# A change to a kernel

A Trainium2 kernel in raw Bass for eight cores. Each change is traced through the code before it is run; then its result is given, and at the end why.

## The inputs

From the reference program:

~~~python
D_MODEL = 1024
BATCH = 1
SEQ = 1024
DEPTH = 1
PLE_DIM = 256
HG_WIDTH = 512
HG_HEADS = 4
HG_DK = HG_WIDTH // HG_HEADS
HG_CHUNK = 64
AT_WIDTH = D_MODEL - HG_WIDTH
AT_HEAD_DIM = 64
AT_Q_HEADS = AT_WIDTH // AT_HEAD_DIM
AT_KV_HEADS = 2
AT_GROUP = AT_Q_HEADS // AT_KV_HEADS
WINDOW = 128
D_FF = 2816
CONV_W = 3
EPS = 1e-6
MASK_VALUE = -1e30
LB_FLOOR = 1e-30
SPLIT_SIZES = [HG_WIDTH, HG_WIDTH, HG_WIDTH, HG_WIDTH, AT_WIDTH,
               AT_KV_HEADS * AT_HEAD_DIM, AT_KV_HEADS * AT_HEAD_DIM]
IN_WIDTH = sum(SPLIT_SIZES)
kernel_name = "hymba_style_hgrn2_swa_sink_convffn_ple"
_drawn_inputs = setup_inputs
def setup_inputs(seed: int = 0) -> dict:
    key = jax.random.key(seed)
    ks = jax.random.split(key, 20)
    f32 = jnp.float32
    nrm = lambda k, shape, s: jax.random.normal(k, shape, f32) * s
    res_scale = (2.0 * DEPTH) ** -0.5
    return {
        "x": nrm(ks[0], (BATCH, SEQ, D_MODEL), 1.0),
        "p": nrm(ks[1], (DEPTH, BATCH, SEQ, PLE_DIM), 1.0),
        "g_mix": 1.0 + nrm(ks[2], (DEPTH, D_MODEL), 0.02),
        "w_in": nrm(ks[3], (DEPTH, D_MODEL, IN_WIDTH), D_MODEL ** -0.5),
        "lb_logits": nrm(ks[4], (DEPTH, HG_WIDTH), 0.1),
        "hg_norm_g": 1.0 + nrm(ks[5], (DEPTH, HG_WIDTH), 0.02),
        "attn_sinks": nrm(ks[6], (DEPTH, AT_Q_HEADS), 0.5),
        "w_out": nrm(ks[7], (DEPTH, D_MODEL, D_MODEL), D_MODEL ** -0.5 * res_scale),
        "g_ffn": 1.0 + nrm(ks[8], (DEPTH, D_MODEL), 0.02),
        "w_up": nrm(ks[9], (DEPTH, D_MODEL, 2 * D_FF), D_MODEL ** -0.5),
        "conv_w": nrm(ks[10], (DEPTH, CONV_W, D_FF), CONV_W ** -0.5),
        "conv_b": nrm(ks[11], (DEPTH, D_FF), 0.01),
        "w_down": nrm(ks[12], (DEPTH, D_FF, D_MODEL), D_FF ** -0.5 * res_scale),
        "g_ple": 1.0 + nrm(ks[13], (DEPTH, D_MODEL), 0.02),
        "w_ple_gate": nrm(ks[14], (DEPTH, D_MODEL, D_MODEL), D_MODEL ** -0.5),
        "w_ple_up": nrm(ks[15], (DEPTH, PLE_DIM, D_MODEL), PLE_DIM ** -0.5 * res_scale),
        "g_final": 1.0 + nrm(ks[16], (D_MODEL,), 0.02),
    }
def setup_inputs(seed=0):
    import zlib
    import numpy as np
    out = dict(_drawn_inputs(seed))
    spreads = {}
    factors = {'g_mix': 8.0,
     'hg_norm_g': 28.605,
     'attn_sinks': 200.0,
     'g_ffn': 5.658,
     'conv_b': 33.57,
     'g_ple': 200.0,
     'g_final': 23.358,
     'w_ple_gate': 9.067}
    for name, (base, spread) in spreads.items():
        noise = np.random.default_rng([zlib.crc32(name.encode()), seed]).standard_normal(out[name].shape)
        drawn = base * np.exp(spread * noise) if base else spread * noise
        out[name] = __import__('jax').numpy.asarray(drawn.astype(out[name].dtype))
    for name, factor in factors.items():
        out[name] = (out[name] * factor).astype(out[name].dtype)
    return out
~~~

## The kernel

This version passes the check below. Parts that the changes do not touch are left out, as marked.

~~~python
from contextlib import ExitStack
import numpy as np
import concourse.bass as bass
import concourse.mybir as mybir
F32 = mybir.dt.float32
F32R = mybir.dt.float32r
BF16 = mybir.dt.bfloat16
U16 = mybir.dt.uint16
ALU = mybir.AluOpType
ACT = mybir.ActivationFunctionType
AX = mybir.AxisListType
NCORES = 8
P = 128
S = 1024
D = 1024
OWN = S // NCORES
HALO = 2
OH = OWN + HALO
KEYS = OWN + P + 2
KT = D // P
NT = S // P
HH = 4
HW = HH * P
QH, KVH, DH = 8, 2, 64
GR = QH // KVH
F = 2816
FT = F // P
PD = 256
PK = PD // P
EPS = 1e-6
MASK_VALUE = -1e30
LB_FLOOR = 1e-30
LEVELS = 7
HALF = 512
G_MIX, G_FFN, G_PLE = 0, KT, 2 * KT
CONV_W = 3 * KT
CONV_B = CONV_W + 3 * FT
LB = CONV_B + FT
HGG = LB + HH
NVEC = HGG + HH
UNIT = 1024
SLOTS = 11
SPLIT_SLOTS = 4
GT_FROM, GT_EVERY = 2, 2
UP_LEAD = 4
GATE_LEAD = 3
EARLY_DOWN = 4
LAST_DOWN = FT - 4
WARM = 8
# ... lines 50 to 64 left out
def gate_tile(i):
    n, odd = divmod(i - GT_FROM, GT_EVERY)
    return n if not odd and 0 <= n < KT else None
UNITS = unit_order()
AT = {u: i for i, u in enumerate(UNITS)}
SPLIT = {u: i for i, u in enumerate([u for u in UNITS if u[0] in "VKZE"] + [("D", i) for i in range(FT)])}
WHOLE = {u: i for i, u in enumerate(u for u in UNITS if u[0] in "QAGOUW")}
def trunk_kernel(nc, srcs, vecs_d, masks_d, level_mask_d, sink_d, sink_halo_d, pT_d, g_final_d, out_d):
    ctx = ExitStack()
    with ctx:
        def sb(scope, name, shape, dt=F32):
            return scope.enter_context(nc.sbuf_tensor(name, shape, dt))
        def sem(name):
            return ctx.enter_context(nc.semaphore(name))
        ident = sb(ctx, "ident", [P, P])
        ident_b = sb(ctx, "ident_b", [P, P], BF16)
        ones = sb(ctx, "ones", [P, P])
# ... lines 82 to 97 left out
        fk_last = sb(ctx, "fk_last", [P, 2, HH])
# ... lines 99 to 112 left out
            v_tok = sb(scope, "v_tok", [P, NT, HW])
# ... lines 114 to 119 left out
        with ExitStack() as scope:
            R = sb(scope, "R", [P, S])
# ... lines 122 to 160 left out
                q_all = sb(inner, "q_all", [P, HH, OH])
                Ql = sb(inner, "Ql", [P, HH, P + 2])
                attT = sb(inner, "attT", [P, HW])
                S2 = sb(inner, "S2", [P, HW])
                S1 = sb(inner, "S1", [P, HW])
                probsT = sb(inner, "probsT", [P, QH, 2 * P + HALO])
                osq = sb(inner, "osq", [P, HH, OH])
                aq_halo = sb(inner, "aq_halo", [P, GR * HALO])
# ... lines 169 to 173 left out
                zg = sb(inner, "zg", [P, HH, OH])
                sg = sb(inner, "sg", [P, HH, OH])
                o_sb = sb(inner, "o_sb", [P, HH, OH])
                o_col = sb(inner, "o_col", [P, 2, HH])
# ... lines 178 to 185 left out
            k_row = sb(scope, "k_row", [1, HW])
            aqT = sb(scope, "aqT", [P, GR, OH])
# ... lines 188 to 201 left out
        B = [ctx.enter_context(nc.psum_tensor(f"B{n}", [P, HALF], F32)) for n in range(8)]
        FIRST = (("V", 0), ("x", 0))
        FIRST_TILES = 2
        def piece(kind, n):
            cut = UNIT // 2 if kind == "V" else FIRST_TILES * P
            return slice(0, cut) if n == 0 else slice(cut, UNIT)
# ... lines 208 to 223 left out
        def slot(unit):
            if unit[0] == "D" and unit[1] < EARLY_DOWN:
                return wd_early[:, unit[1], :]
            return ring[:, AT[unit] % SLOTS, :]
        def arrived(eng, unit):
            if unit not in AT:
                eng.wait_ge(s["early_down_in"], 16 * EARLY_DOWN)
                return
            if unit in FIRST:
                eng.wait_ge(s["first_" + unit[0].lower()], 16)
            eng.wait_ge(slot_in[AT[unit] % SLOTS], 16 * (AT[unit] // SLOTS) + 16)
        def freed(eng, unit):
            kind, n = unit
            if kind == "x":
                eng.wait_ge(s["u_lo"], n + 1)
                eng.wait_ge(s["squared"], n + 1)
                eng.wait_ge(s["x_kept"], n + 1)
            elif unit in SPLIT:
                eng.wait_ge(s["w_lo"], SPLIT[unit] + 1)
            else:
                eng.wait_ge(s["whole_used"], WHOLE[unit] + 1)
        def early_down(sp, ns):
            for n in ns:
                sp.dma_start(slot(("D", n)), srcs["D"][n]).then_inc(s["early_down_in"], 16)
        def gate_weights(sp, ns):
            for n in ns:
                sp.dma_start(gt_raw[:, n, :], srcs["T"][n]).then_inc(s["gate_w_in"], 16)
        def turned(k):
            return B[(6, 7, 3, 0)[k // 2]][:, P * (k % 2):P * (k % 2) + P]
        def parts(unit):
            return sp_hi[:, SPLIT[unit] % SPLIT_SLOTS, :], sp_lo[:, SPLIT[unit] % SPLIT_SLOTS, :]
        def vec(at, n=0):
            return vecs[:, at + n:at + n + 1]
        def halves(n):
            return slice(HALF * n, HALF * n + HALF)
        def pair(n):
            return B[n][:, 0:2 * OH].rearrange("p (a c) -> p a c", a=2)
        def head(j, g):
            return 4 * (j // 2) + 2 * g + j % 2
        def low(t, b):
            return t.rearrange("p (c two r) -> p c two r", two=2, r=b)[:, :, 0, :]
        def high(t, b):
            return t.rearrange("p (c two r) -> p c two r", two=2, r=b)[:, :, 1, :]
        def total(l):
            if l == 0:
                return f_own[:, :, :].rearrange("p a c -> p (a c)")
            at = sum(HW >> m for m in range(1, l))
            return totals[:, at:at + (HW >> l)]
        SCORE_BANK = (6, 7, 1, 0)
        A_BANK, B_BANK = (3, 6, 7), (4, 5, 2)
        OUT_BANK = (6, 7, 4, 5)
        CHUNKS = ((0, 512, 4), (512, 768, 5), (768, 1024, 2))
        STORES = ((0, 320), (320, 640), (640, 1024))
        SETUP_STEPS = 6
        block = ctx.enter_context(nc.Block())
        @block.sync
        def _(sp):
# ... lines 281 to 285 left out
            for i, unit in enumerate(UNITS):
# ... lines 287 to 292 left out
                if unit == ("O", 4):
# ... lines 294 to 298 left out
                    sp.wait_ge(s["scored"], GR)
                    sp.wait_ge(s["halo_out"], 1)
                    gate_weights(sp, (1,))
                elif unit == ("O", 6):
                    sp.wait_ge(s["probs_turned"], GR)
                    sp.wait_ge(s["k_level"], LEVELS - 1)
                    sp.wait_ge(s["q_level"], LEVELS + 1)
                    sp.wait_ge(s["halo_turned"], 1)
                    gate_weights(sp, range(2, 5))
                elif unit == ("O", 7):
                    sp.wait_ge(s["o_ready"], 2)
                    sp.wait_ge(s["attended"], 2)
                    sp.wait_ge(s["o_summed"], 1)
                    early_down(sp, range(2))
                elif unit == ("U", 1):
                    sp.wait_ge(s["y_hg"], 1)
# ... lines 315 to 333 left out
            nc.gpsimd.tensor_copy(ident_b[:, :], ident[:, :]).then_inc(s["setup"], 1)
# ... lines 335 to 356 left out
                nc.gpsimd.tensor_copy(fk_last[:, 1, a:a + 1], Kg[:, P:P + 1]).then_inc(s["own_kept"], 1)
# ... lines 358 to 393 left out
        def _(act):
            act.dma_start(vecs[:, :], vecs_d).then_inc(s["vecs_in"], 16)
            def split_high(unit):
                n = SPLIT[unit]
                arrived(act, unit)
                if n >= SPLIT_SLOTS:
                    act.wait_ge(s["split_used"], n - SPLIT_SLOTS + 1)
                nc.scalar.activation(parts(unit)[0], slot(unit), ACT.Copy).then_inc(s["w_hi"], 1)
# ... lines 402 to 441 left out
            def gates(a):
                act.wait_ge(s["z_ready"], 2 * a + 2)
                if a:
                    act.wait_ge(s["kd_ready"], a)
                    act.wait_ge(s["own_kept"], a)
                nc.scalar.activation(Fg[:, :], Zg[:, :], ACT.Sigmoid).then_inc(s["sig"], 1)
                nc.scalar.activation(Kg[:, :], Zg[:, :], ACT.Sigmoid, scale=-1.0).then_inc(s["sig"], 1)
            def decayed_keys_out(a):
                act.wait_ge(s["kd_turned"], a + 1)
                if a:
                    act.wait_ge(s["state_done"], a)
                nc.scalar.activation(kd_tok[:, 0:HALF], B[0][:, :], ACT.Copy)
                nc.scalar.activation(kd_tok[:, HALF:(NT - 1) * P], B[1][:, 0:(NT - 1) * P - HALF],
                                     ACT.Copy).then_inc(s["kd_out"], 1)
# ... lines 456 to 489 left out
            for h in range(4):
                nc.scalar.activation(probs[:, h, :], probs[:, h, :], ACT.Copy,
                                     scale=sden[:, 4, h:h + 1]).then_inc(s["normed_act"], 1)
            for j in range(0, GR, 2):
                act.wait_ge(s["probs_turned"], j + 1)
                nc.scalar.activation(probsT[:, 2 * j:2 * j + 2, 0:2 * P],
                                     B[SCORE_BANK[j]][:, :].rearrange("p (a c) -> p a c", a=2), ACT.Copy).then_inc(s["probsT_act"], 1)
            act.wait_ge(s["halo_turned"], 1)
            for g in range(KVH):
                own_heads = probsT[:, :, 2 * P:2 * P + HALO].rearrange("p (j g i) t -> p g j i t", g=KVH, i=2)[:, g]
                nc.scalar.activation(own_heads, B[3][:, 400 + 8 * g:408 + 8 * g].rearrange(
                    "p (j i t) -> p j i t", i=2, t=HALO), ACT.Copy)
            nc.scalar.activation(probsT_last[:, :, :].rearrange("p a c -> p (a c)"), B[3][0:1, 416:432],
                                 ACT.Copy).then_inc(s["halo_probsT"], 1)
            for n in range(2):
                act.wait_ge(s["o_ready"], n + 1)
                nc.scalar.activation(osq[:, 2 * n:2 * n + 2, :], pair(4 + n), ACT.Square).then_inc(s["o_squared"], 1)
                nc.scalar.activation(o_sb[:, 2 * n:2 * n + 2, :], pair(4 + n), ACT.Copy).then_inc(s["o_out"], 1)
            for n in range(2):
                act.wait_ge(s["attended"], n + 1)
                nc.scalar.activation(yT[:, HH + 2 * n:HH + 2 * n + 2, :], pair(6 + n), ACT.Copy).then_inc(s["y_att"], 1)
            for n in range(2):
                c = slice(0, 3) if n == 0 else slice(3, HH)
                act.wait_ge(s["zg_ready"], n + 1)
                nc.scalar.activation(sg[:, c, :], zg[:, c, :], ACT.Sigmoid).then_inc(s["sig_g"], 1)
            act.wait_ge(s["split_used"], SPLIT[("E", PK - 1)] + 1)
            for half in range(2):
                nc.scalar.activation(embed[:, halves(half)], B[half][:, :], ACT.Copy).then_inc(s["embed_out"], 1)
            act.dma_start(g_final[:, :], g_final_d.to_broadcast([P, D])).then_inc(s["gain_in"], 16)
            for n in range(KT):
# ... lines 520 to 527 left out
            def gate_high(n):
                act.wait_ge(s["gate_w_in"], 16 * KT)
                act.wait_ge(s["w_lo"], SPLIT[("D", min(n, EARLY_DOWN - 1))] + 1)
                nc.scalar.activation(gt_hi[:, n, :], gt_raw[:, n, :], ACT.Copy).then_inc(s["gate_w_hi"], 1)
# ... lines 532 to 568 left out
        def _(pe):
# ... lines 570 to 620 left out
            def forget(a, within=None):
                n = 4 + 2 * (a % 2)
                if a >= 2:
                    pe.wait_ge(s["z_ready"], 2 * a - 2)
                else:
                    pe.wait_ge(s["v_out_act"], n // 2 + 1)
                    pe.wait_ge(s["v_out_dve"], n // 2 + 1)
                project(("Z", a), [B[n][:, :], B[n + 1][:, :]], [halves(0), halves(1)],
                        within).then_inc(s["split_used"], 1)
            def turn_decayed_keys(a):
                pe.wait_ge(s["kd_ready"], a + 1)
                if a:
                    pe.wait_ge(s["kd_out"], a)
                else:
                    pe.wait_ge(s["keys_out"], 2)
                for t in range(NT - 1):
                    tr = nc.tensor.transpose(B[t // 4][:, P * (t % 4):P * (t % 4) + P],
                                             Zg[:, P * (t + 1):P * (t + 2)], ident[:, :])
                tr.then_inc(s["kd_turned"], 1)
            def state(a):
                pe.wait_ge(s["kd_out"], a + 1)
                for t in range(NT - 1):
                    mm = nc.tensor.matmul(B[2][:, P * a:P * a + P], kd_tok[:, P * t:P * t + P],
                                          v_tok[:, t + 1, P * a:P * a + P], start=(t == 0), stop=(t == NT - 2))
                mm.then_inc(s["state_done"], 1)
            def spread_rstd():
                for half in range(2):
                    pe.wait_ge(s["diag_ready"], half + 1)
                    nc.tensor.matmul(B[2 + half][:, :], ones_r[:, :], dg_hi[:, halves(half)], start=True, stop=False)
                    nc.tensor.matmul(B[2 + half][:, :], ones_r[:, :], dg_lo[:, halves(half)], start=False,
                                     stop=True).then_inc(s["spread"], 1)
# ... lines 652 to 660 left out
            def whole(unit, dst, rhs, ks=range(KT)):
                arrived(pe, unit)
                w = slot(unit)
                for k in ks:
                    mm = nc.tensor.matmul(dst, w[:, P * k:P * k + P], rhs(k), start=(k == 0), stop=(k == KT - 1))
                if k == KT - 1:
                    mm.then_inc(s["whole_used"], 1)
            def own(k):
                return u_own[:, k, :]
# ... lines 670 to 674 left out
                    state(HH - 2)
            turn_decayed_keys(HH - 1)
            pe.wait_ge(s["z_ready"], 2 * HH)
            for n in range(GR):
                whole(("A", n), pair(6 + n // 2)[:, n % 2, :], own)
                if n == 0:
                    state(HH - 1)
                    pe.wait_ge(s["own_kept"], HH)
                    pe.wait_ge(s["av_out"], 1)
                    for a in range(HH):
                        tr = nc.tensor.transpose(B[3][0:1, P * a:P * a + P], fk_last[:, 1, a:a + 1], ident[:, :])
                    tr.then_inc(s["krow_turned"], 1)
            pe.wait_ge(s["krow_out"], 1)
            for a in range(HH):
                c = slice(P * a, P * a + P)
                mm = nc.tensor.matmul(B[3][:, c], k_row[0:1, c], v_tok[0:1, 1, c], start=True, stop=True)
            mm.then_inc(s["rank_one"], 1)
            pe.wait_ge(s["aq_out"], 2)
            pe.wait_ge(s["masks_ready"], 1)
            pe.wait_ge(s["setup"], SETUP_STEPS)
            def score_pair(j):
                if j == 1:
                    pe.wait_ge(s["kd_out"], HH)
                for n in (2 * j, 2 * j + 1):
                    nc.tensor.matmul(B[SCORE_BANK[n]][:, :].rearrange("p (i k) -> p i k", i=2), ident_b[:, :],
                                     masks_b[:, 0:2 * P].unsqueeze(1).to_broadcast([P, 2, 2 * P]), start=True, stop=False)
                for i in range(2):
                    for n in (2 * j, 2 * j + 1):
                        g = n % KVH
                        rows = slice(DH * g, DH * g + DH)
                        mm = nc.tensor.matmul(B[SCORE_BANK[n]][:, 2 * P * i:2 * P * i + 2 * P],
                                              aqT[rows, 2 * j + i, 0:P], akT[rows, 0:2 * P], start=False, stop=(i == 1))
                        if i:
                            mm.then_inc(s["scored"], 1)
            def halo_score(g):
                pe.wait_ge(s["halo_out"], 1)
                pe.wait_ge(s["state_last"], 1)
                if g:
                    pe.wait_ge(s["halo_scored"], g)
                rows = slice(DH * g, DH * g + DH)
                dst = B[3][0:8, (P + 1) * g:(P + 1) * g + P + 1]
                nc.tensor.matmul(dst, aq_halo[rows, :], akT[rows, P:2 * P + 1], start=True, stop=False)
                mm = nc.tensor.matmul(dst, ident_b[0:8, 0:8], masks_b[0:8, 2 * P:3 * P + 1], start=False, stop=True)
                mm.then_inc(s["halo_scored"], 1)
            def level(l):
                bank = 4 + (l + 1) % 2
                if l < 0:
                    pe.wait_ge(s["q_ready"], 2)
                    pe.wait_ge(s["own_kept"], HH)
                else:
                    pe.wait_ge(s["q_level"], l + 1)
                    if l:
                        pe.wait_ge(s["k_level"], l)
                        pe.wait_ge(s["picked"], l)
                for a in range(HH):
                    if l < 0:
                        mm = nc.tensor.matmul(B[bank][:, P * a:P * a + P], k_own[:, a, :], q_all[:, a, 0:P],
                                              start=True, stop=True)
                    else:
                        b = 1 << l
                        mm = nc.tensor.matmul(B[bank][:, 64 * a:64 * a + 64].rearrange("p (c r) -> p c r", r=b),
                                              k_own[:, a, :], low(Ql[:, a, 0:P], b), start=True, stop=True)
                mm.then_inc(s["level_product"], 1)
            def output_gate(n, ks=range(KT)):
                if n == 0:
                    pe.wait_ge(s["state_out"], 1)
                whole(("G", n), B[2][:, OH * n:OH * n + OH] if n < 3 else B[3][:, 0:OH], own, ks)
            def turn_probs(j):
                pe.wait_ge(s["normed_act" if j < 2 else "normed"], 2 * j + 2 if j < 2 else 1)
                for i in range(2):
                    for t in range(2):
                        tr = nc.tensor.transpose(B[SCORE_BANK[j]][:, P * (2 * i + t):P * (2 * i + t) + P],
                                                 probs[:, 2 * j + i, P * t:P * t + P], ident[:, :])
                tr.then_inc(s["probs_turned"], 1)
            level(-1)
            score_pair(0)
            level(0)
            score_pair(1)
            level(1)
            output_gate(0, range(KT // 2))
            level(2)
            output_gate(0, range(KT // 2, KT))
            halo_score(0)
            level(3)
            halo_score(1)
            output_gate(1)
            level(4)
            output_gate(2, range(KT // 2))
            turn_probs(0)
            turn_probs(1)
            level(5)
            turn_probs(2)
            turn_probs(3)
            level(6)
            output_gate(2, range(KT // 2, KT))
            pe.wait_ge(s["halo_normed"], 1)
            for g in range(KVH):
                nc.tensor.transpose(B[3][:, 400 + 8 * g:408 + 8 * g], probs_halo[:, g, 0:P], ident[0:8, 0:8])
                tr = nc.tensor.transpose(B[3][0:1, 416 + 8 * g:424 + 8 * g], probs_halo[:, g, P:P + 1], ident[0:8, 0:8])
            tr.then_inc(s["halo_turned"], 1)
            pe.wait_ge(s["picked"], LEVELS + 1)
            pe.wait_ge(s["q_level"], LEVELS + 1)
            for a in range(HH):
                c = slice(P * a, P * a + P)
                dst = pair(4 + a // 2)[:, a % 2, :]
                nc.tensor.matmul(dst[:, 0:P + 1], S1[:, c], Ql[:, a, 0:P + 1], start=True, stop=False)
                nc.tensor.matmul(dst[:, 0:P], v_tok[:, 0, c], attT[:, c], start=False, stop=True)
                mm = nc.tensor.matmul(dst[:, P + 1:OH], S2[:, c], q_all[:, a, P + 1:OH], start=True, stop=True)
                if a % 2:
                    mm.then_inc(s["o_ready"], 1)
            for n in range(2):
                pe.wait_ge(s["probsT_act"], n + 1)
                pe.wait_ge(s["probsT_dve"], n + 1)
                if n == 0:
                    pe.wait_ge(s["halo_probsT"], 1)
                for i in range(2):
                    for g in range(KVH):
                        rows = slice(DH * g, DH * g + DH)
# ... lines 793 to 801 left out
                                          probsT_last[:, g, 4 * n:4 * n + 4].rearrange("p (i t) -> p i t", t=HALO),
                                          start=False, stop=True)
                mm.then_inc(s["attended"], 1)
            pe.wait_ge(s["zg_ready"], 1)
            for a in range(HH):
                pe.wait_ge(s["o_squared"], a // 2 + 1)
                nc.tensor.matmul(B[2][:, a:a + 1], osq[:, a, 0:P], ones[:, 0:1], start=True, stop=True)
                mm = nc.tensor.matmul(B[2][0:HALO, HH + a:HH + a + 1], osq[:, a, P:OH], ones[:, 0:1], start=True, stop=True)
            mm.then_inc(s["o_summed"], 1)
            output_gate(HH - 1)
            pe.wait_ge(s["probsT_act"], 2)
            pe.wait_ge(s["probsT_dve"], 2)
            pe.wait_ge(s["p_lo"], 1)
            for k in range(PK):
                n = SPLIT[("E", k)]
# ... lines 817 to 830 left out
            def out_part(n, ks):
                for k in ks:
                    mm = nc.tensor.matmul(B[OUT_BANK[n % 4]][:, 0:OH], slot(("O", n))[:, P * k:P * k + P], yT[:, k, :],
                                          start=(k == HH), stop=(k == HH - 1))
                return mm
# ... lines 836 to 863 left out
            def up_b(i):
                unit = ("W", i)
                if i >= 3:
                    pe.wait_ge(s["g_ready"], i - 2)
                elif i == 2:
                    pe.wait_ge(s["R2_ready"], 1)
                else:
                    pe.wait_ge(s["h1_ready"], KT)
                whole(unit, B[B_BANK[i % 3]][:, 0:P], lambda k: u2[:, k, 0:P])
            def turn_h1():
                pe.wait_ge(s["embed_out"], 2)
                for n in range(KT):
                    tr = nc.tensor.transpose(B[n // 4][:, P * (n % 4):P * (n % 4) + P], h1[:, n, 0:P], ident[:, :])
                    if n % 4 == 3:
                        tr.then_inc(s["h1_turned"], 1)
# ... lines 879 to 918 left out
            def turn_h2(n):
                if n == 0:
                    pe.wait_ge(s["g_ready"], FT)
                pe.wait_ge(s["h2_ready"], n + 1)
                for k in (2 * n, 2 * n + 1):
                    tr = nc.tensor.transpose(turned(k), h2[:, P * k:P * k + P], ident[:, :])
                tr.then_inc(s["u3_turned"], 1)
# ... lines 926 to 952 left out
        def _(dve):
            def split_low(unit):
                n = SPLIT[unit]
                dve.wait_ge(s["w_hi"], n + 1)
                hi, lo = parts(unit)
                nc.vector.tensor_tensor(lo, slot(unit), hi.bitcast(F32), ALU.subtract).then_inc(s["w_lo"], 1)
# ... lines 959 to 993 left out
            nc.vector.tensor_copy(masks_b[:, :], masks[:, :]).then_inc(s["masks_ready"], 1)
# ... lines 995 to 1057 left out
            def over_heads(heads):
                return R[:, 0:OH].unsqueeze(1).to_broadcast([P, heads, OH])
            for n in range(2):
                c = slice(2 * n, 2 * n + 2)
                dve.wait_ge(s["whole_used"], WHOLE[("Q", 2 * n + 1)] + 1)
                nc.vector.tensor_tensor(zq[:, c, :], pair(4 + n), over_heads(2), ALU.mult).then_inc(s["zq_ready"], 1)
            for n in range(2):
                c = slice(2 * n, 2 * n + 2)
                dve.wait_ge(s["sig_q"], n + 1)
                nc.vector.tensor_tensor(q_all[:, c, :], zq[:, c, :], sgq[:, c, :], ALU.mult).then_inc(s["q_ready"], 1)
            dve.wait_ge(s["q_ready"], 2)
            dve.wait_ge(s["own_kept"], HH)
            nc.vector.tensor_copy(Ql[:, :, P:P + 1], q_all[:, :, P:P + 1])
            nc.vector.tensor_tensor(Ql[:, :, 0:P], q_all[:, :, 0:P], f_own[:, :, :],
                                    ALU.mult).then_inc(s["q_level"], 1)
            for n in range(2):
                dve.wait_ge(s["whole_used"], WHOLE[("A", 2 * n + 1)] + 1)
                nc.vector.tensor_tensor(aqT[:, 2 * n:2 * n + 2, :], pair(6 + n), over_heads(2),
                                        ALU.mult).then_inc(s["aq_out"], 1)
            dve.wait_ge(s["aq_out"], 2)
            nc.vector.tensor_copy(aq_halo[:, :].rearrange("p (j t) -> p j t", t=HALO),
                                  aqT[:, :, P:OH]).then_inc(s["halo_out"], 1)
            dve.wait_ge(s["state_out"], 1)
            dve.wait_ge(s["rank_one"], 1)
            for a in range(HH):
                c = slice(P * a, P * a + P)
                st = nc.vector.scalar_tensor_tensor(out=S1[:, c], in0=S2[:, c], scalar=fk_last[:, 0, a:a + 1],
                                                    in1=B[3][:, c], op0=ALU.mult, op1=ALU.add)
            st.then_inc(s["state_last"], 1)
            def next_level(l):
                b = 1 << l
                dve.wait_ge(s["level_product"], l + 2)
                dve.wait_ge(s["q_level"], l + 1)
                if l:
                    dve.wait_ge(s["total_ready"], l)
                t = total(l).rearrange("p (c two) -> p c two", two=2)
                later = Ql[:, :, 0:P].rearrange("p a (c two r) -> p a c two r", two=2, r=b)[:, :, :, 0, :]
                block_total = total(l).rearrange("p (a c two) -> p a c two", a=HH, two=2)[:, :, :, 1]
                nc.vector.tensor_tensor(later, later, block_total.unsqueeze(3).to_broadcast([P, HH, P // (2 * b), b]),
                                        ALU.mult).then_inc(s["q_level"], 1)
                if l < LEVELS - 1:
                    nc.vector.tensor_tensor(total(l + 1), t[:, :, 0], t[:, :, 1], ALU.mult).then_inc(s["total_ready"], 1)
            def pick(l):
                dve.wait_ge(s["level_product"], l + 2)
                bank = B[4 + (l + 1) % 2]
                if l < 0:
                    dve.wait_ge(s["att_zero"], 1)
                    dve.wait_ge(s["masks_in"], 32)
                    nc.vector.copy_predicated(attT[:, :].rearrange("p (a t) -> p a t", t=P),
                                              ident_b[:, :].bitcast(U16).unsqueeze(1).to_broadcast([P, HH, P]),
                                              bank[:, :].rearrange("p (a t) -> p a t", t=P)).then_inc(s["picked"], 1)
                    return
                b = 1 << l
                dve.wait_ge(s["picked"], l + 1)
                nc.vector.copy_predicated(low(attT[:, :], b),
                                          level_mask[:, 128 * l:128 * l + 128].bitcast(U16).rearrange("p (c r) -> p c r", r=b),
                                          bank[:, 0:256].rearrange("p (c r) -> p c r", r=b)).then_inc(s["picked"], 1)
            def row_max(j):
                dve.wait_ge(s["scored"], j + 1)
                nc.vector.tensor_reduce(smax[:, 0, KVH * j:KVH * j + KVH],
                                        B[SCORE_BANK[j]][:, :].rearrange("p (g k) -> p g k", g=KVH), AX.X,
                                        ALU.max).then_inc(s["max_step"], 1)
            def max_out(m, den, sinks, before, done):
                nc.vector.scalar_tensor_tensor(out=m[:, 1, :], in0=m[:, 0, :], scalar=DH ** -0.5, in1=sinks[:, :],
                                               op0=ALU.mult, op1=ALU.max).then_inc(s["max_step"], 1)
                dve.wait_ge(s["max_step"], before + 1)
                nc.vector.tensor_tensor(den[:, 1, :], sinks[:, :], m[:, 1, :], ALU.subtract)
                nc.vector.tensor_scalar(m[:, 2, :], m[:, 1, :], -1.0, None, ALU.mult).then_inc(s[done], 1)
            pick(-1)
            row_max(0)
            next_level(0)
            pick(0)
            row_max(1)
            next_level(1)
            pick(1)
            row_max(2)
            row_max(3)
            dve.wait_ge(s["sink_in"], 32)
            dve.wait_ge(s["max_step"], GR)
            max_out(smax, sden, sink, GR, "max_ready")
            next_level(2)
            pick(2)
            dve.wait_ge(s["halo_scored"], KVH)
            nc.vector.tensor_reduce(hmax[:, 0, :], B[3][0:8, 0:2 * (P + 1)].rearrange("p (g k) -> p g k", g=KVH), AX.X,
                                    ALU.max).then_inc(s["max_step"], 1)
            dve.wait_ge(s["max_step"], GR + 2)
            max_out(hmax, hden, sink_halo, GR + 2, "halo_max")
            next_level(3)
            pick(3)
            def denominators(den, before):
                nc.vector.tensor_tensor(den[:, 3, :], den[:, 0, :], den[:, 2, :], ALU.add).then_inc(s["den_step"], 1)
                dve.wait_ge(s["den_step"], before + 1)
                nc.vector.reciprocal(den[:, 4, :], den[:, 3, :]).then_inc(s["den_step"], 1)
                dve.wait_ge(s["den_step"], before + 2)
# ... lines 1152 to 1154 left out
            nc.vector.tensor_tensor(probs[:, 4:8, :], probs[:, 4:8, :],
                                    sden[:, 4, 4:8].unsqueeze(2).to_broadcast([P, 4, 2 * P]),
                                    ALU.mult).then_inc(s["normed"], 1)
            next_level(4)
            pick(4)
            dve.wait_ge(s["halo_exped"], 2)
            dve.wait_ge(s["halo_sink_exped"], 1)
            denominators(hden, 2)
            nc.vector.tensor_tensor(probs_halo[:, :, :], probs_halo[:, :, :],
                                    hden[:, 4, :].unsqueeze(2).to_broadcast([8, KVH, P + 1]),
                                    ALU.mult).then_inc(s["halo_normed"], 1)
            next_level(5)
            pick(5)
            next_level(6)
            pick(6)
            for j in range(1, GR, 2):
                dve.wait_ge(s["probs_turned"], j + 1)
                nc.vector.tensor_copy(probsT[:, 2 * j:2 * j + 2, 0:2 * P],
                                      B[SCORE_BANK[j]][:, :].rearrange("p (a c) -> p a c", a=2)).then_inc(s["probsT_dve"], 1)
            dve.wait_ge(s["p_hi"], 1)
            nc.vector.tensor_tensor(pT_lo[:, :, :], pT[:, :, :], pT_hi[:, :, :].bitcast(F32),
                                    ALU.subtract).then_inc(s["p_lo"], 1)
            def gate_scaled(n):
                c = slice(0, 3) if n == 0 else slice(3, HH)
                src = B[2][:, 0:3 * OH].rearrange("p (a c) -> p a c", c=OH) if n == 0 else B[3][:, 0:OH].unsqueeze(1)
                dve.wait_ge(s["whole_used"], WHOLE[("G", HH - 1 if n else HH - 2)] + 1)
                nc.vector.tensor_tensor(zg[:, c, :], src, over_heads(1 if n else 3), ALU.mult).then_inc(s["zg_ready"], 1)
            gate_scaled(0)
            nc.vector.memset(o_col[:, 1, :], 1.0).then_inc(s["o_mean"], 1)
            for k in range(PK):
                split_low(("E", k))
            dve.wait_ge(s["o_summed"], 1)
            dve.wait_ge(s["o_mean"], 1)
            nc.vector.tensor_scalar(o_col[:, 0, :], B[2][:, 0:HH], 1.0 / P, EPS, ALU.mult, ALU.add)
            nc.vector.tensor_scalar(o_col[0:HALO, 1, :], B[2][0:HALO, HH:2 * HH], 1.0 / P, EPS, ALU.mult,
                                    ALU.add).then_inc(s["o_mean"], 1)
            gate_scaled(1)
            dve.wait_ge(s["o_rstd"], 1)
# ... lines 1193 to 1266 left out
            def h2_part(n):
                c = slice(2 * P * n, 2 * P * n + 2 * P)
                at = 2 * P * (n % 2)
                dve.wait_ge(s["down_done"], n // 2 + 1)
                nc.vector.scalar_tensor_tensor(out=h2[:, c], in0=B[n // 2][:, at:at + 2 * P], scalar=col2[:, 0:1], in1=h2[:, c],
                                               op0=ALU.mult, op1=ALU.add).then_inc(s["h2_ready"], 1)
            def u3_low(k):
                dve.wait_ge(s["u3_hi"], 2 * (k // 2) + 2)
                nc.vector.scalar_tensor_tensor(out=ul3[:, k, :], in0=turned(k), scalar=vec(G_PLE, k),
                                               in1=uh3[:, k, :].bitcast(F32), op0=ALU.mult,
                                               op1=ALU.subtract).then_inc(s["u3_lo"], 1)
# ... lines 1278 to 1305 left out
def level_picks():
    key, picks = np.arange(P)[:, None], []
    for l in range(LEVELS):
        b = 1 << l
        block = np.tile(np.repeat(np.arange(64 // b), b), HH)[None, :]
        picks.append((key >= 2 * b * block + b) & (key < 2 * b * block + 2 * b))
    return np.where(np.concatenate(picks, 1), 0x3F80, 0).astype(np.uint16).view(np.float32)
def tiles_of_columns(w):
    d, n = w.shape
    return np.ascontiguousarray(w.reshape(d // P, P, n // P, P).transpose(2, 1, 0, 3)).reshape(n // P, P, d)
def columns(v):
    return v.reshape(-1, P).T
def kernel(x, p, g_mix, w_in, lb_logits, hg_norm_g, attn_sinks, w_out, g_ffn, w_up, conv_w, conv_b, w_down, g_ple,
# ... lines 1319 to 1346 left out
    for core in range(NCORES):
# ... lines 1348 to 1359 left out
    def dram(name):
        a = in_maps[0][name]
        return nc.dram_tensor(f"{name}_in", a.shape, F32, kind="ExternalInput").ap()
    srcs = {name: dram(f"w_{name}") for name in ["x", *shared]}
    out = nc.dram_tensor("out", (P, D), F32, kind="ExternalOutput").ap()
# ... lines 1365 to 1369 left out
~~~

## The check

Each version is built for the chip and then run in the instruction-level simulator with its race detector on. The run must end, and the outputs must be finite and agree with the reference within bounds. A version can fail by a data race, a semaphore race, a deadlock, NaN or inf, wrong values, a read of memory that it has not written, or a refusal by the build. The simulator fills memory that was never written with NaN and refuses most reads of bytes that still belong to an earlier tile.

## Change 1, to the kernel above

~~~diff
--- before.py
+++ after.py
@@ -269,7 +269,7 @@
                 return f_own[:, :, :].rearrange("p a c -> p (a c)")
             at = sum(HW >> m for m in range(1, l))
             return totals[:, at:at + (HW >> l)]
-        SCORE_BANK = (6, 7, 1, 0)
+        SCORE_BANK = (1, 0, 6, 7)
         A_BANK, B_BANK = (3, 6, 7), (4, 5, 2)
         OUT_BANK = (6, 7, 4, 5)
         CHUNKS = ((0, 512, 4), (512, 768, 5), (768, 1024, 2))
@@ -308,7 +308,7 @@
                 elif unit == ("O", 7):
                     sp.wait_ge(s["o_ready"], 2)
                     sp.wait_ge(s["attended"], 2)
-                    sp.wait_ge(s["o_summed"], 1)
+                    sp.wait_ge(s["o_summed"], 2)
                     early_down(sp, range(2))
                 elif unit == ("U", 1):
                     sp.wait_ge(s["y_hg"], 1)
@@ -490,6 +490,10 @@
             for h in range(4):
                 nc.scalar.activation(probs[:, h, :], probs[:, h, :], ACT.Copy,
                                      scale=sden[:, 4, h:h + 1]).then_inc(s["normed_act"], 1)
+            for n in range(2):
+                act.wait_ge(s["o_ready"], n + 1)
+                nc.scalar.activation(osq[:, 2 * n:2 * n + 2, :], pair(4 + n), ACT.Square).then_inc(s["o_squared"], 1)
+                nc.scalar.activation(o_sb[:, 2 * n:2 * n + 2, :], pair(4 + n), ACT.Copy).then_inc(s["o_out"], 1)
             for j in range(0, GR, 2):
                 act.wait_ge(s["probs_turned"], j + 1)
                 nc.scalar.activation(probsT[:, 2 * j:2 * j + 2, 0:2 * P],
@@ -501,10 +505,6 @@
                     "p (j i t) -> p j i t", i=2, t=HALO), ACT.Copy)
             nc.scalar.activation(probsT_last[:, :, :].rearrange("p a c -> p (a c)"), B[3][0:1, 416:432],
                                  ACT.Copy).then_inc(s["halo_probsT"], 1)
-            for n in range(2):
-                act.wait_ge(s["o_ready"], n + 1)
-                nc.scalar.activation(osq[:, 2 * n:2 * n + 2, :], pair(4 + n), ACT.Square).then_inc(s["o_squared"], 1)
-                nc.scalar.activation(o_sb[:, 2 * n:2 * n + 2, :], pair(4 + n), ACT.Copy).then_inc(s["o_out"], 1)
             for n in range(2):
                 act.wait_ge(s["attended"], n + 1)
                 nc.scalar.activation(yT[:, HH + 2 * n:HH + 2 * n + 2, :], pair(6 + n), ACT.Copy).then_inc(s["y_att"], 1)
@@ -675,25 +675,25 @@
                     state(HH - 2)
             turn_decayed_keys(HH - 1)
             pe.wait_ge(s["z_ready"], 2 * HH)
-            for n in range(GR):
+            def attention_queries(n):
                 whole(("A", n), pair(6 + n // 2)[:, n % 2, :], own)
-                if n == 0:
-                    state(HH - 1)
-                    pe.wait_ge(s["own_kept"], HH)
-                    pe.wait_ge(s["av_out"], 1)
-                    for a in range(HH):
-                        tr = nc.tensor.transpose(B[3][0:1, P * a:P * a + P], fk_last[:, 1, a:a + 1], ident[:, :])
-                    tr.then_inc(s["krow_turned"], 1)
-            pe.wait_ge(s["krow_out"], 1)
-            for a in range(HH):
-                c = slice(P * a, P * a + P)
-                mm = nc.tensor.matmul(B[3][:, c], k_row[0:1, c], v_tok[0:1, 1, c], start=True, stop=True)
-            mm.then_inc(s["rank_one"], 1)
-            pe.wait_ge(s["aq_out"], 2)
-            pe.wait_ge(s["masks_ready"], 1)
-            pe.wait_ge(s["setup"], SETUP_STEPS)
+            def turn_last_keys():
+                pe.wait_ge(s["own_kept"], HH)
+                pe.wait_ge(s["av_out"], 1)
+                for a in range(HH):
+                    tr = nc.tensor.transpose(B[3][0:1, P * a:P * a + P], fk_last[:, 1, a:a + 1], ident[:, :])
+                tr.then_inc(s["krow_turned"], 1)
+            def rank_one():
+                pe.wait_ge(s["krow_out"], 1)
+                for a in range(HH):
+                    c = slice(P * a, P * a + P)
+                    mm = nc.tensor.matmul(B[3][:, c], k_row[0:1, c], v_tok[0:1, 1, c], start=True, stop=True)
+                mm.then_inc(s["rank_one"], 1)
             def score_pair(j):
-                if j == 1:
+                pe.wait_ge(s["aq_out"], j + 1)
+                if j == 0:
+                    pe.wait_ge(s["masks_ready"], 1)
+                    pe.wait_ge(s["setup"], SETUP_STEPS)
                     pe.wait_ge(s["kd_out"], HH)
                 for n in (2 * j, 2 * j + 1):
                     nc.tensor.matmul(B[SCORE_BANK[n]][:, :].rearrange("p (i k) -> p i k", i=2), ident_b[:, :],
@@ -746,46 +746,62 @@
                         tr = nc.tensor.transpose(B[SCORE_BANK[j]][:, P * (2 * i + t):P * (2 * i + t) + P],
                                                  probs[:, 2 * j + i, P * t:P * t + P], ident[:, :])
                 tr.then_inc(s["probs_turned"], 1)
+            def recurrence_out():
+                pe.wait_ge(s["picked"], LEVELS + 1)
+                pe.wait_ge(s["q_level"], LEVELS + 1)
+                pe.wait_ge(s["state_last"], 1)
+                for a in range(HH):
+                    c = slice(P * a, P * a + P)
+                    dst = pair(4 + a // 2)[:, a % 2, :]
+                    nc.tensor.matmul(dst[:, 0:P + 1], S1[:, c], Ql[:, a, 0:P + 1], start=True, stop=False)
+                    nc.tensor.matmul(dst[:, 0:P], v_tok[:, 0, c], attT[:, c], start=False, stop=True)
+                    mm = nc.tensor.matmul(dst[:, P + 1:OH], S2[:, c], q_all[:, a, P + 1:OH], start=True, stop=True)
+                    if a % 2:
+                        mm.then_inc(s["o_ready"], 1)
+            def sum_squares(n):
+                pe.wait_ge(s["zg_ready"], 1)
+                pe.wait_ge(s["o_squared"], n + 1)
+                for a in (2 * n, 2 * n + 1):
+                    nc.tensor.matmul(B[2][:, a:a + 1], osq[:, a, 0:P], ones[:, 0:1], start=True, stop=True)
+                    mm = nc.tensor.matmul(B[2][0:HALO, HH + a:HH + a + 1], osq[:, a, P:OH], ones[:, 0:1], start=True,
+                                          stop=True)
+                mm.then_inc(s["o_summed"], 1)
+            attention_queries(0)
             level(-1)
+            state(HH - 1)
+            turn_last_keys()
+            level(0)
+            attention_queries(1)
+            level(1)
+            attention_queries(2)
+            level(2)
             score_pair(0)
-            level(0)
+            rank_one()
+            level(3)
+            attention_queries(3)
+            level(4)
             score_pair(1)
-            level(1)
-            output_gate(0, range(KT // 2))
-            level(2)
-            output_gate(0, range(KT // 2, KT))
+            level(5)
             halo_score(0)
-            level(3)
+            output_gate(0)
+            level(6)
             halo_score(1)
             output_gate(1)
-            level(4)
-            output_gate(2, range(KT // 2))
-            turn_probs(0)
-            turn_probs(1)
-            level(5)
-            turn_probs(2)
-            turn_probs(3)
-            level(6)
-            output_gate(2, range(KT // 2, KT))
+            recurrence_out()
+            output_gate(2)
+            for j in range(GR):
+                turn_probs(j)
+            sum_squares(0)
+            sum_squares(1)
             pe.wait_ge(s["halo_normed"], 1)
             for g in range(KVH):
                 nc.tensor.transpose(B[3][:, 400 + 8 * g:408 + 8 * g], probs_halo[:, g, 0:P], ident[0:8, 0:8])
                 tr = nc.tensor.transpose(B[3][0:1, 416 + 8 * g:424 + 8 * g], probs_halo[:, g, P:P + 1], ident[0:8, 0:8])
             tr.then_inc(s["halo_turned"], 1)
-            pe.wait_ge(s["picked"], LEVELS + 1)
-            pe.wait_ge(s["q_level"], LEVELS + 1)
-            for a in range(HH):
-                c = slice(P * a, P * a + P)
-                dst = pair(4 + a // 2)[:, a % 2, :]
-                nc.tensor.matmul(dst[:, 0:P + 1], S1[:, c], Ql[:, a, 0:P + 1], start=True, stop=False)
-                nc.tensor.matmul(dst[:, 0:P], v_tok[:, 0, c], attT[:, c], start=False, stop=True)
-                mm = nc.tensor.matmul(dst[:, P + 1:OH], S2[:, c], q_all[:, a, P + 1:OH], start=True, stop=True)
-                if a % 2:
-                    mm.then_inc(s["o_ready"], 1)
             for n in range(2):
-                pe.wait_ge(s["probsT_act"], n + 1)
-                pe.wait_ge(s["probsT_dve"], n + 1)
                 if n == 0:
+                    pe.wait_ge(s["probsT_act"], 2)
+                    pe.wait_ge(s["probsT_dve"], 2)
                     pe.wait_ge(s["halo_probsT"], 1)
                 for i in range(2):
                     for g in range(KVH):
@@ -802,15 +818,7 @@
                                           probsT_last[:, g, 4 * n:4 * n + 4].rearrange("p (i t) -> p i t", t=HALO),
                                           start=False, stop=True)
                 mm.then_inc(s["attended"], 1)
-            pe.wait_ge(s["zg_ready"], 1)
-            for a in range(HH):
-                pe.wait_ge(s["o_squared"], a // 2 + 1)
-                nc.tensor.matmul(B[2][:, a:a + 1], osq[:, a, 0:P], ones[:, 0:1], start=True, stop=True)
-                mm = nc.tensor.matmul(B[2][0:HALO, HH + a:HH + a + 1], osq[:, a, P:OH], ones[:, 0:1], start=True, stop=True)
-            mm.then_inc(s["o_summed"], 1)
             output_gate(HH - 1)
-            pe.wait_ge(s["probsT_act"], 2)
-            pe.wait_ge(s["probsT_dve"], 2)
             pe.wait_ge(s["p_lo"], 1)
             for k in range(PK):
                 n = SPLIT[("E", k)]
@@ -1070,33 +1078,37 @@
             nc.vector.tensor_copy(Ql[:, :, P:P + 1], q_all[:, :, P:P + 1])
             nc.vector.tensor_tensor(Ql[:, :, 0:P], q_all[:, :, 0:P], f_own[:, :, :],
                                     ALU.mult).then_inc(s["q_level"], 1)
-            for n in range(2):
+            def attention_queries_out(n):
                 dve.wait_ge(s["whole_used"], WHOLE[("A", 2 * n + 1)] + 1)
                 nc.vector.tensor_tensor(aqT[:, 2 * n:2 * n + 2, :], pair(6 + n), over_heads(2),
                                         ALU.mult).then_inc(s["aq_out"], 1)
-            dve.wait_ge(s["aq_out"], 2)
-            nc.vector.tensor_copy(aq_halo[:, :].rearrange("p (j t) -> p j t", t=HALO),
-                                  aqT[:, :, P:OH]).then_inc(s["halo_out"], 1)
-            dve.wait_ge(s["state_out"], 1)
-            dve.wait_ge(s["rank_one"], 1)
-            for a in range(HH):
-                c = slice(P * a, P * a + P)
-                st = nc.vector.scalar_tensor_tensor(out=S1[:, c], in0=S2[:, c], scalar=fk_last[:, 0, a:a + 1],
-                                                    in1=B[3][:, c], op0=ALU.mult, op1=ALU.add)
-            st.then_inc(s["state_last"], 1)
+            def halo_queries():
+                dve.wait_ge(s["aq_out"], 2)
+                nc.vector.tensor_copy(aq_halo[:, :].rearrange("p (j t) -> p j t", t=HALO),
+                                      aqT[:, :, P:OH]).then_inc(s["halo_out"], 1)
+            def last_state():
+                dve.wait_ge(s["state_out"], 1)
+                dve.wait_ge(s["rank_one"], 1)
+                for a in range(HH):
+                    c = slice(P * a, P * a + P)
+                    st = nc.vector.scalar_tensor_tensor(out=S1[:, c], in0=S2[:, c], scalar=fk_last[:, 0, a:a + 1],
+                                                        in1=B[3][:, c], op0=ALU.mult, op1=ALU.add)
+                st.then_inc(s["state_last"], 1)
+            def block_totals(l):
+                if l:
+                    dve.wait_ge(s["total_ready"], l)
+                t = total(l).rearrange("p (c two) -> p c two", two=2)
+                nc.vector.tensor_tensor(total(l + 1), t[:, :, 0], t[:, :, 1], ALU.mult).then_inc(s["total_ready"], 1)
             def next_level(l):
                 b = 1 << l
                 dve.wait_ge(s["level_product"], l + 2)
                 dve.wait_ge(s["q_level"], l + 1)
                 if l:
                     dve.wait_ge(s["total_ready"], l)
-                t = total(l).rearrange("p (c two) -> p c two", two=2)
                 later = Ql[:, :, 0:P].rearrange("p a (c two r) -> p a c two r", two=2, r=b)[:, :, :, 0, :]
                 block_total = total(l).rearrange("p (a c two) -> p a c two", a=HH, two=2)[:, :, :, 1]
                 nc.vector.tensor_tensor(later, later, block_total.unsqueeze(3).to_broadcast([P, HH, P // (2 * b), b]),
                                         ALU.mult).then_inc(s["q_level"], 1)
-                if l < LEVELS - 1:
-                    nc.vector.tensor_tensor(total(l + 1), t[:, :, 0], t[:, :, 1], ALU.mult).then_inc(s["total_ready"], 1)
             def pick(l):
                 dve.wait_ge(s["level_product"], l + 2)
                 bank = B[4 + (l + 1) % 2]
@@ -1123,27 +1135,41 @@
                 dve.wait_ge(s["max_step"], before + 1)
                 nc.vector.tensor_tensor(den[:, 1, :], sinks[:, :], m[:, 1, :], ALU.subtract)
                 nc.vector.tensor_scalar(m[:, 2, :], m[:, 1, :], -1.0, None, ALU.mult).then_inc(s[done], 1)
+            block_totals(0)
             pick(-1)
-            row_max(0)
+            block_totals(1)
+            for l in range(2, LEVELS - 1):
+                block_totals(l)
             next_level(0)
             pick(0)
-            row_max(1)
+            attention_queries_out(0)
             next_level(1)
             pick(1)
+            next_level(2)
+            pick(2)
+            row_max(0)
+            row_max(1)
+            next_level(3)
+            pick(3)
+            last_state()
+            attention_queries_out(1)
+            halo_queries()
+            next_level(4)
+            pick(4)
             row_max(2)
             row_max(3)
             dve.wait_ge(s["sink_in"], 32)
             dve.wait_ge(s["max_step"], GR)
             max_out(smax, sden, sink, GR, "max_ready")
-            next_level(2)
-            pick(2)
+            next_level(5)
+            pick(5)
+            next_level(6)
+            pick(6)
             dve.wait_ge(s["halo_scored"], KVH)
             nc.vector.tensor_reduce(hmax[:, 0, :], B[3][0:8, 0:2 * (P + 1)].rearrange("p (g k) -> p g k", g=KVH), AX.X,
                                     ALU.max).then_inc(s["max_step"], 1)
             dve.wait_ge(s["max_step"], GR + 2)
             max_out(hmax, hden, sink_halo, GR + 2, "halo_max")
-            next_level(3)
-            pick(3)
             def denominators(den, before):
                 nc.vector.tensor_tensor(den[:, 3, :], den[:, 0, :], den[:, 2, :], ALU.add).then_inc(s["den_step"], 1)
                 dve.wait_ge(s["den_step"], before + 1)
@@ -1155,18 +1181,18 @@
             nc.vector.tensor_tensor(probs[:, 4:8, :], probs[:, 4:8, :],
                                     sden[:, 4, 4:8].unsqueeze(2).to_broadcast([P, 4, 2 * P]),
                                     ALU.mult).then_inc(s["normed"], 1)
-            next_level(4)
-            pick(4)
             dve.wait_ge(s["halo_exped"], 2)
             dve.wait_ge(s["halo_sink_exped"], 1)
             denominators(hden, 2)
             nc.vector.tensor_tensor(probs_halo[:, :, :], probs_halo[:, :, :],
                                     hden[:, 4, :].unsqueeze(2).to_broadcast([8, KVH, P + 1]),
                                     ALU.mult).then_inc(s["halo_normed"], 1)
-            next_level(5)
-            pick(5)
-            next_level(6)
-            pick(6)
+            def gate_scaled(n):
+                c = slice(0, 3) if n == 0 else slice(3, HH)
+                src = B[2][:, 0:3 * OH].rearrange("p (a c) -> p a c", c=OH) if n == 0 else B[3][:, 0:OH].unsqueeze(1)
+                dve.wait_ge(s["whole_used"], WHOLE[("G", HH - 1 if n else HH - 2)] + 1)
+                nc.vector.tensor_tensor(zg[:, c, :], src, over_heads(1 if n else 3), ALU.mult).then_inc(s["zg_ready"], 1)
+            gate_scaled(0)
             for j in range(1, GR, 2):
                 dve.wait_ge(s["probs_turned"], j + 1)
                 nc.vector.tensor_copy(probsT[:, 2 * j:2 * j + 2, 0:2 * P],
@@ -1174,16 +1200,10 @@
             dve.wait_ge(s["p_hi"], 1)
             nc.vector.tensor_tensor(pT_lo[:, :, :], pT[:, :, :], pT_hi[:, :, :].bitcast(F32),
                                     ALU.subtract).then_inc(s["p_lo"], 1)
-            def gate_scaled(n):
-                c = slice(0, 3) if n == 0 else slice(3, HH)
-                src = B[2][:, 0:3 * OH].rearrange("p (a c) -> p a c", c=OH) if n == 0 else B[3][:, 0:OH].unsqueeze(1)
-                dve.wait_ge(s["whole_used"], WHOLE[("G", HH - 1 if n else HH - 2)] + 1)
-                nc.vector.tensor_tensor(zg[:, c, :], src, over_heads(1 if n else 3), ALU.mult).then_inc(s["zg_ready"], 1)
-            gate_scaled(0)
             nc.vector.memset(o_col[:, 1, :], 1.0).then_inc(s["o_mean"], 1)
             for k in range(PK):
                 split_low(("E", k))
-            dve.wait_ge(s["o_summed"], 1)
+            dve.wait_ge(s["o_summed"], 2)
             dve.wait_ge(s["o_mean"], 1)
             nc.vector.tensor_scalar(o_col[:, 0, :], B[2][:, 0:HH], 1.0 / P, EPS, ALU.mult, ALU.add)
             nc.vector.tensor_scalar(o_col[0:HALO, 1, :], B[2][0:HALO, HH:2 * HH], 1.0 / P, EPS, ALU.mult,
~~~

### Trace

1. The hunks, in order.
 - SCORE_BANK goes from (6,7,1,0) to (1,0,6,7).
 - The sync queue's `("O", 7)` wait on `o_summed` becomes 2.
 - ACT: the `o_ready` loop (osq, o_sb, banks 4 and 5) moves ahead of the probsT copies.
 - PE: the A projections, the key turn and rank_one become functions and the `state(HH-1)` call moves; the `aq_out`, `masks_ready` and `setup` waits move into `score_pair`, whose `kd_out` wait goes from j == 1 to j == 0.
 - PE: new main order, with recurrence_out and sum_squares (two `o_summed` increments) before the halo turn; probsT waits change.
 - DVE: aq, halo and last-state pieces become functions; `block_totals` is hoisted out of `next_level`; the order changes; `gate_scaled(0)` goes ahead of the probsT copies; `o_summed` is waited to 2.

2. Score banks. Pair 0 writes banks 1 and 0. Their last reader is ACT's `decayed_keys_out(3)`, and `pe.wait_ge(s["kd_out"], HH)` now sits at j == 0. Pair 1 writes banks 6 and 7, which held A0..A3; its `aq_out` wait is 2, so DVE has read both. Pair 0 reads `aqT[rows, 0..1]`, written by `attention_queries_out(0)`, and waits for `aq_out` 1. DVE later writes aqT 2:4, which is disjoint.

3. Level banks. `level(-1)` is product 1 in bank 4, level 0 is in bank 5, level 1 in bank 4, level 6 in bank 5. Bank 4 held Q0/Q1; `q_ready` 2 follows the zq reads on DVE. Level l waits `picked` >= l, and pick(l-2) brings it to l, so level 3 (bank 4) follows pick(1) and level 6 (bank 5) follows pick(4).

4. Does PE against DVE make a cycle?
 - Level 1 needs `q_level` 2, from next_level(0), after product 2.
 - DVE then takes `attention_queries_out(0)`, which needs A1, and A1 precedes level 1 on PE.
 - Level 2 needs `q_level` 3, from next_level(1). After pick(2), row_max(0) needs `scored` 1; score_pair(0) follows level 2 and needs only `aq_out` 1.
 - next_level(3) needs product 5, which is after rank_one.
 - DVE's last_state needs `rank_one` and `state_out`. `attention_queries_out(1)` needs A3, which lies between levels 3 and 4; PE level 4 needs `q_level` 5 and `picked` 4, both earlier on DVE.
 - row_max(2) needs score_pair(1), which needs `aq_out` 2, already issued.
 - Level 6 follows halo_score(0) (`halo_out`, `state_last`, both before next_level(4)). hmax follows pick(6) and needs halo_score(1), after level 6.
 No cycle appears between these two queues.

5. The tail. recurrence_out needs `picked` 8 (pick(6)), `q_level` 8 (1 plus seven) and `state_last`. turn_probs(0) needs `normed_act` 2, and ACT produces all four before it blocks on `o_ready`. turn_probs(2) needs `normed`, before halo_normed on DVE. sum_squares(0) needs `zg_ready` 1: gate_scaled(0) needs G2, which PE issues before turn_probs. `o_squared` 2 comes from ACT before its probsT copies. The halo turn needs `halo_normed`, earlier on DVE. ACT then waits `halo_turned`, and PE needs nothing from ACT's later lines before it. This part drains.

6. Moved `setup`: pick(-1) reads `ident_b`, written by GpSimd with a `setup` increment. Formerly a PE wait for `setup` 6 stood shortly before `level(-1)`; now that wait is in score_pair(0), after it. Is the read unordered? DVE itself waits `own_kept` HH before Ql, and that increment is on a GpSimd copy later in the same stream than the ident_b copy. The Trainium skill's TensorE page calls GpSimd strict FIFO per Q7 core, and its GPSIMD page says completion needs all eight cores. The four-head wait therefore covers the earlier copy on each core. Closed by `dve.wait_ge(s["own_kept"], HH)`. masks_b keeps its wait in score_pair(0).

7. block_totals. Calls l = 0, 1, then 2..5: six increments, as formerly. Call l waits for `total_ready` l and writes total(l+1); regions start at 0, 256, 384 and so on, so they are disjoint. total(0) is f_own, behind `own_kept`. next_level(l) still waits for l. The first write is earlier than product 2 now; whether those bytes alias an older buffer lies in left-out allocation lines.

8. Bank 2 and bank 3.
 - state(3) writes B2 columns 384:512; output_gate(0) waits `state_out`. G0..G2 are read by gate_scaled(0); sum_squares waits for `zg_ready`. DVE reads B2 after `o_summed` 2, with PE then in banks 3, 6 and 7.
 - B3: the key turn waits `av_out`; rank_one waits `krow_out`; halo_score waits `state_last`. hmax reads after `halo_scored` 2. The 400..431 transposes wait `halo_normed`. G3 writes columns 0:130 after `halo_probsT`, so ACT has finished.

9. Bank reuse by the attention outputs. pair(6) and pair(7) now hold turned probabilities of j = 2 (ACT) and j = 3 (DVE). PE waits at n == 0 for `probsT_act` 2 and `probsT_dve` 2, which covers both banks and also banks 0 and 1 for the embed. The removed later copies of those waits are thus covered.

10. Banks 4 and 5 in recurrence_out: after `o_ready` 1 PE writes bank 5 while ACT reads bank 4, distinct banks. The sub-group starts clear bits only after earlier groups in the bank are complete, since per head `dst[:, 0:P]` accumulates before the next start.

11. Counters: `max_step` still reads 4, 5, 6, 7 in that order. WHOLE order on PE remains A0..A3, G0..G3. The `O,4` wait (`scored` 4, `halo_out` 1) now means more PE work done, not less; `O,6` likewise, as halo_turned follows recurrence_out. `o_summed` 2 lies before G3, as formerly, so the sync queue adds no cycle.

12. ACT between the gates and the normalisation is left out. PE now needs `q_ready`, hence `sig_q`, before state(3) and the key turn. If ACT waited for `state_done` 4 or `krow_turned` before the sig_q sigmoids, PE and ACT would block each other. Those lines are not visible, so the question stays open and nothing printed shows the bad order.

13. Early osq: ACT writes osq and o_sb before the probability transposes. The names differ from probs and probsT; overlay placement is left out. No printed line shows a clash.

14. Weighing. Every printed bank, count and wait closes. The riskiest new access is the attention output in banks 6 and 7 over the turned scores, closed by the doubled probsT waits at n == 0. Remaining risk is the unseen ACT order (a deadlock) and, less, an unseen overlay. The forecast is a pass.

Verdict before the run: it passes the check (chance of passing: 75 in 100).

### Result

The version passed the check. It also gave the right result on a Trainium2 chip.

## Why change 1 passed

A near version failed with a data race:

~~~text
PsumBankConflict: PSUM bank conflict (core 0): DVE READ(B3) and the earlier Activation READ(B3) both use PSUM bank 3, partitions 0-31, and nothing orders them: the earlier instruction is Activation instruction #87 and engine DVE is only synchronized with Activation instructions through #81.
Prior Instruction I-605 : ACT Activation out=[dt.float32@probsT_last_set:[[16, 1], [1, 16]]] in=[dt.float32@B3_set+416:[[512, 1], [1, 16]], 0, 1, 0] func=ActivationFunctionType.Copy  update:S[halo_probsT]++1
[cut]
~~~

From that version to this one (the hunks that bear on the fault; 3 others are left out):

~~~diff
--- before.py
+++ after.py
@@ -271,5 +271,4 @@
             return totals[:, at:at + (HW >> l)]
         SCORE_BANK = (1, 0, 6, 7)
-        O_SUMS = 440
         A_BANK, B_BANK = (3, 6, 7), (4, 5, 2)
         OUT_BANK = (6, 7, 4, 5)
@@ -761,9 +760,10 @@
                         mm.then_inc(s["o_ready"], 1)
             def sum_squares(n):
+                pe.wait_ge(s["zg_ready"], 1)
                 pe.wait_ge(s["o_squared"], n + 1)
                 for a in (2 * n, 2 * n + 1):
-                    nc.tensor.matmul(B[3][:, O_SUMS + a:O_SUMS + a + 1], osq[:, a, 0:P], ones[:, 0:1], start=True, stop=True)
-                    mm = nc.tensor.matmul(B[3][0:HALO, O_SUMS + HH + a:O_SUMS + HH + a + 1], osq[:, a, P:OH],
-                                          ones[:, 0:1], start=True, stop=True)
+                    nc.tensor.matmul(B[2][:, a:a + 1], osq[:, a, 0:P], ones[:, 0:1], start=True, stop=True)
+                    mm = nc.tensor.matmul(B[2][0:HALO, HH + a:HH + a + 1], osq[:, a, P:OH], ones[:, 0:1], start=True,
+                                          stop=True)
                 mm.then_inc(s["o_summed"], 1)
             attention_queries(0)
@@ -1208,6 +1206,6 @@
             dve.wait_ge(s["o_summed"], 2)
             dve.wait_ge(s["o_mean"], 1)
-            nc.vector.tensor_scalar(o_col[:, 0, :], B[3][:, O_SUMS:O_SUMS + HH], 1.0 / P, EPS, ALU.mult, ALU.add)
-            nc.vector.tensor_scalar(o_col[0:HALO, 1, :], B[3][0:HALO, O_SUMS + HH:O_SUMS + 2 * HH], 1.0 / P, EPS, ALU.mult,
+            nc.vector.tensor_scalar(o_col[:, 0, :], B[2][:, 0:HH], 1.0 / P, EPS, ALU.mult, ALU.add)
+            nc.vector.tensor_scalar(o_col[0:HALO, 1, :], B[2][0:HALO, HH:2 * HH], 1.0 / P, EPS, ALU.mult,
                                     ALU.add).then_inc(s["o_mean"], 1)
             gate_scaled(1)
~~~

The easiest place to break is the sum of squares. PE now raises `o_summed` before the halo transposes, so DVE's read of the sums can run beside ACT's halo copies from bank 3. The line that keeps it right is `nc.tensor.matmul(B[2][:, a:a + 1], ...)`, with DVE reading `B[2][:, 0:HH]`: at that point no printed ACT instruction uses bank 2. The order before it is `pe.wait_ge(s["zg_ready"], 1)`, since `gate_scaled(0)` must first read G0 to G2 from bank 2.

The near version put the sums at `B[3][:, O_SUMS + a...]`. DVE's wait for `o_summed` 2 reaches back through `o_squared` 2 to ACT's second Square. Counting back from #87 along the printed ACT lines, that Square is likely #81. The copy to `probsT_last` is #87, after `halo_turned`, and no wait joins it to DVE's read. The message names that copy. By elimination the DVE instruction is one of the two `o_col` reads: of the other printed DVE reads of bank 3 from the halo scores on, the `hmax` read comes before `halo_normed`, for which the halo transposes wait, `gate_scaled(1)` waits for G3, which follows `halo_probsT`, and `u3_low` comes after `gate_scaled(1)` on DVE.

The rule comes from the message and the Trainium skill's PSUM page: two engines may not use one bank and quadrant unordered, reads and disjoint columns included. DVE's later bank 3 read, in `gate_scaled(1)`, is safe because PE passes `halo_probsT` before G3.

The trace in hindsight. The forecast was right. Step 8 decided it: the sums sit in bank 2 behind `zg_ready`, and G3 follows `halo_probsT`. Three steps state too much, without changing the forecast. Step 13 puts ACT's writes of `osq` and `o_sb` before the probability transposes; they are ahead of ACT's own probsT copies, but no printed wait holds PE's `turn_probs` for them, so the two can overlap. Step 4 says `score_pair(0)` needs only `aq_out` 1, although it also waits for `masks_ready`, `setup` and `kd_out`. Step 8 lists PE's banks during DVE's read of the sums as 3, 6 and 7, but PE may by then also be writing the embed in banks 0 and 1; bank 2 is still not among them. Step 14 ranked banks 6 and 7 as riskiest; that access is closed as step 9 says, but the near version broke at the sums instead. Step 4 followed PE and DVE and left out `k_level`, whose producer is not printed. Steps 7, 12 and 13 rested on left-out lines: the allocation of `totals`, ACT's order before the normalisation, and the overlay of `osq`. The pass settles these for the simulated run, and the chip run gave the right result.

To carry over. When a PSUM result is signalled earlier in a reordered raw kernel, list every engine still using its bank, at other columns and for reads too, and check that the consumer's waits reach past those accesses.
